# A change to a kernel

A Trainium2 kernel in raw Bass. Each change is traced through the code before it is run; then its result is given, and at the end why.

## The inputs

From the reference program:

~~~python
D_MODEL = 1024
BATCH = 1
SEQ = 256
DEPTH = 2
N_MIXERS = 2
PLE_DIM = 256
FFN_HIDDEN = ((8 * D_MODEL // 3 + 255) // 256) * 256
DA_HEADS = 8
DA_HEAD_DIM = D_MODEL // (2 * DA_HEADS)
Q_BLOCK = 128
NA_HEADS = 16
NA_HEAD_DIM = D_MODEL // NA_HEADS
GRID_W = 64
NA_KR = 8
NA_KC = 16
NORM_EPS = 1e-6
SUBLN_EPS = 1e-5
N_HEADS = 16
HEAD_DIM = D_MODEL // N_HEADS
HD = N_HEADS * HEAD_DIM
D_FF = ((8 * D_MODEL + 3 * 256 - 1) // (3 * 256)) * 256
BLOCK_Q = 128
N_A = DEPTH // 2
N_B = DEPTH - N_A
EPS = 1e-6
_drawn_inputs = setup_inputs
def setup_inputs(seed=0):
    out = dict(first_inputs(seed))
    for name, value in second_inputs(seed + 1).items():
        if name != "x":
            out[name + "_2"] = value
    return out
def setup_inputs(seed=0):
    import zlib
    import numpy as np
    out = dict(_drawn_inputs(seed))
    spreads = {}
    factors = {'norm_ple': 5.791,
     'da_lambda_k1': 8.0,
     'da_lambda_q2': 8.0,
     'na_b_qkv': 3.836,
     'attn_norm_g_2': 2.789,
     'shared_norm_g_2': 3.397,
     'shared_b_f_2': 5.372,
     'shared_k_norm_g_2': 8.0,
     'fox_q_norm_g_2': 8.0,
     'ple_norm_g_2': 8.0}
    for name, (base, spread) in spreads.items():
        noise = np.random.default_rng([zlib.crc32(name.encode()), seed]).standard_normal(out[name].shape)
        drawn = base * np.exp(spread * noise) if base else spread * noise
        out[name] = __import__('jax').numpy.asarray(drawn.astype(out[name].dtype))
    for name, factor in factors.items():
        out[name] = (out[name] * factor).astype(out[name].dtype)
    return out
~~~

## The kernel

This version passes the check below. Parts that the changes do not touch are left out, as marked.

~~~python
from contextlib import ExitStack
import math
import concourse.bass as bass
from concourse import mybir
F32 = mybir.dt.float32
F32R = mybir.dt.float32r
U16 = mybir.dt.uint16
BF16 = mybir.dt.bfloat16
ALU = mybir.AluOpType
ACT = mybir.ActivationFunctionType
AX_X = mybir.AxisListType.X
P = 128
S = 256
T = S // P
D = 1024
KB = D // P
# ... lines 17 to 29 left out
RING = 6
AHEAD = RING - 2
# ... lines 32 to 35 left out
def x_part(kb):
    return [n for n, (k0, k1) in enumerate(X_PARTS) if k0 <= kb < k1][0]
def splits(u):
    return u + 1 + min(u + 1, 2)
def landed(u):
    return 32 * (u // RING + (u % RING > 1))
LO_AHEAD = AHEAD - 1
U_QKV = 0
QK_UNITS, V_UNITS = KB // 2, KB // 4
GROUP_UNITS = QK_UNITS + V_UNITS
U_WO = U_QKV + HG * GROUP_UNITS
SIDE_SLOT = U_WO + 6
GAIN_SLOT = 14
U_GU0 = U_WO + KB
U_FFN = U_GU0 + 4
U_DOWN_LAST = U_FFN + 6 * (NG - 1)
U_PROJ = U_DOWN_LAST + 2
U_GATE = U_PROJ + 2
UNITS = U_GATE + KB
G_WO, G_DOWN, G_GATE, GROUPS = 4, 5, 6, 7
def outs(b, L, g):
    if b < 2:
        return GROUPS * L + g
    return (GROUPS - HG // 2) * L + (g // 2 if g < G_WO else g - HG // 2)
# ... lines 60 to 83 left out
    return L in (L_NA, L_SB)
# ... lines 85 to 89 left out
def steps(tables, L, s, place="front"):
# ... lines 91 to 113 left out
    if L == L_DA:
        return [(0, b, k) for b in range(2) for k in range(n)]
    return [(q, b, k) for q in range(2) for b in range(2) for k in range(n)]
def all_steps(L, s):
    return [x for place in ("front", "middle", "behind") for x in steps(PE_STEPS, L, s, place)]
def across(L, j):
    return L < L_FX and j > 0
def by_dma(L, j):
    return L in (L_NA, L_SB,) and j < HG - 1
P_TURN = count([(L, j, t) for L in range(LAYERS) for j in range(HG) for t in range(T) if by_dma(L, j)])
DVE_LEAD = 9
RS_SLOT = 6
ACROSS = count([(L, j, b) for L in range(LAYERS) for j in range(HG) for b in range(2)
                if across(L, j) and split_scores(L)])
def tiles_of(name):
    return [int(name[-1])] if name[-1] in "01" else range(T)
FORGET = {2: "flog", 3: "flogB", 5: "flogT", 6: "fcum"}
def halves_at(r):
    return (2 * r, 2 * r + 1)
def turn_events():
    ev = []
# ... lines 135 to 141 stand in the diff
            if L < L_FX and s == RS_SLOT:
                ev.append(("rs", L))
            for name, j in all_steps(L, s):
                if name.startswith("turnqk") and not across(L, j):
                    ev += [("qk", L, j, t) for t in tiles_of(name)]
                elif name == "scores1" and joined(L):
                    ev += [("s", L, j, q) for q in range(2)]
# ... lines 149 to 161 left out
EV = {x: n for n, x in enumerate(EV_LIST)}
# ... lines 163 to 172 left out
def unit_parts(L, s):
# ... lines 174 to 183 left out
    if s < U_GU0:
        return [(0, 1024, GAIN_SUB if L == L_DA else None)]
    if s < U_DOWN_LAST:
        b = s - U_GU0 if s < U_FFN else (s - U_FFN) % 6
# ... lines 188 to 190 left out
    if s < U_GATE:
        return [(0, 1024, None)]
    return [(0, 1024, GAIN_PLE[L] + s - U_GATE)]
def build(nc, a, out):
    ctx = ExitStack()
    with ctx:
# ... lines 197 to 200 left out
        def sem(name):
            return ctx.enter_context(nc.semaphore(name))
        raw = sb("raw", [P, RING, 1024])
        whi = sb("whi", [P, RING, 1024], F32R)
        wlo = sb("wlo", [P, RING, 1024], F32R)
        h = sb("h", [P, T, D])
        xhi = sb("xhi", [P, KB, S], F32R)
        xlo = sb("xlo", [P, KB, S], F32R)
        ohi = sb("ohi", [P, KB, S], F32R)
        olo = sb("olo", [P, KB, S], F32R)
# ... lines 211 to 216 left out
        qkv = sb("qkv", [P, 2, T, 768])
        qkT = sb("qkT", [P, 4, S], F32R)
        z = sb("z", [P, T, 1024])
        aT_gain = sb("aT_gain", [P, T * 1024 + GAIN_ROWS])
        aT, gain = aT_gain[:, 0:T * 1024].rearrange("p (t c) -> p t c", t=T), aT_gain[:, T * 1024:T * 1024 + GAIN_ROWS]
        bias = sb("bias", [P, T, HG, 1024])
        x_slots = aT_gain[:, 0:T * 1024].rearrange("p (k s) -> p k s", s=S)
        planes = aT[:, 0, 512:1024].bitcast(U16).rearrange("p (t h c) -> p t h c", t=T, h=2)
# ... lines 225 to 230 stand in the diff
        qk32 = fin_gain[:, :].rearrange("p (k c) -> p k c", k=4)
        ident = sb("ident", [P, P])
        spare = sb("spare", [P, D // 2])
        junk, rs_across = spare[:, :].bitcast(BF16), spare[:, 0:S]
        ss = sb("ss", [P, len(NORMS), T])
        v2 = sb("v2", [P, T])
# ... lines 237 to 255 left out
        wf = sb("wf", [P, KB, 16])
        wfg = sb("wfg", [P, KB, 16])
        wfhi = sb("wfhi", [P, KB, 16], F32R)
        wflo = sb("wflo", [P, KB, 16], F32R)
# ... lines 260 to 273 left out
        weights_in = [sem(f"weights_in{i}") for i in range(RING)]
        iota_ready, dist_ready = sem("iota_ready"), sem("dist_ready")
        part_in = [sem(f"part_in{i}") for i in range(4)]
        hi_done, lo_done, unit_done = sem("hi_done"), sem("lo_done"), sem("unit_done")
        acc_done = sem("acc_done")
        bank_out = [sem(f"bank_out{b}") for b in range(4)]
        gu_done, gu_out = sem("gu_done"), sem("gu_out")
        sig_done, gmid = sem("sig_done"), sem("gmid")
        gated = sem("gated")
        planes_ready, planes_turned = sem("planes_ready"), sem("planes_turned")
        p_planes, p_turned, p_joined = sem("p_planes"), [sem(f"p_turned{t}") for t in range(T)], sem("p_joined")
        g_joined, g_hi, g_lo = sem("g_joined"), sem("g_hi"), sem("g_lo")
        qk_hi, qk_lo, qk_bias_in = sem("qk_hi"), sem("qk_lo"), sem("qk_bias_in")
# ... lines 287 to 292 stand in the diff
        side_in, misc_in = sem("side_in"), sem("misc_in")
        side_hi, side_lo, lam_loaded = sem("side_hi"), sem("side_lo"), sem("lam_loaded")
        gains_ready = sem("gains_ready")
        consts, zero_ready = sem("consts"), sem("zero_ready")
        scaled_ready = sem("scaled_ready")
        ss_ready, rstd_ready, fin_ready = sem("ss_ready"), sem("rstd_ready"), sem("fin_ready")
        scores_done, z_ready, mx_ready, e_ready = (sem("scores_done"), sem("z_ready"), sem("mx_ready"),
                                                   sem("e_ready"))
        p_ready = sem("p_ready")
        a_ready, sp_ready, arg_ready = sem("a_ready"), sem("sp_ready"), sem("arg_ready")
        so_ready, ro_ready = sem("so_ready"), sem("ro_ready")
        rpb_load, rpb_store = sem("rpb_load"), sem("rpb_store")
        bias_ready, rpb_in = sem("bias_ready"), sem("rpb_in")
        sq_ready, sh_ready, rh_ready = sem("sq_ready"), sem("sh_ready"), sem("rh_ready")
        lam_dot, lam_exp = sem("lam_dot"), sem("lam_exp")
        wf_g, wf_hi, wf_ready = sem("wf_g"), sem("wf_hi"), sem("wf_ready")
        f_ready, f_sp, nfc_ready, nfc_store, nfc_load = (sem("f_ready"), sem("f_sp"), sem("nfc_ready"),
                                                         sem("nfc_store"), [sem(f"nfc_load{j}") for j in range(HG)])
        act_link, dve_link, pool_link = sem("act_link"), sem("dve_link"), sem("pool_link")
        out_stored = sem("out_stored")
# ... lines 313 to 322 left out
        def wait_out(eng, e):
            eng.wait_ge(turn_out[e % 2], e // 2 + 1)
        def p_source(L, j, t):
            return bias[:, t, j, :].bitcast(U16)[:, 0:8 * keys(L, t)]
        def p_target(L, t):
            return aT[:, t, :].bitcast(U16)[:, 0:8 * keys(L, t)]
        def p_halves(tile, L, t, h):
            return tile.bitcast(U16).rearrange("p (x c h) -> p x c h", c=S, h=2)[:, :, 0:keys(L, t), h]
# ... lines 331 to 350 left out
        def x_block(k0, k1):
            return x_slots[:, (k0 - 2) % KB:(k0 - 2) % KB + k1 - k0, :]
        @block.sync
        def _(sp):
            def load(u, parts, turns=0):
                if not isinstance(turns, int) or u >= RING:
                    sp.wait_ge(lo_done, turns * 6 + splits(u - RING))
                for dst, src, n in parts:
                    sp.dma_start(dst, src).then_inc(weights_in[u % RING], 16 * n)
            def rows(w, kb, c0, c1):
                return w[kb * P:(kb + 1) * P, c0:c1]
            def load_x(n):
                k0, k1 = X_PARTS[n]
                if n == 0:
                    sp.dma_start(aT_gain[:, 6 * S:T * 1024 + GAIN_ROWS], a["head"]).then_inc(x_t_in[n], 16)
                    return
                sp.dma_start(x_block(k0, k1), a["x_t"][:, k0:k1, :]).then_inc(x_t_in[n], 16)
            def load_misc(n):
                if n == 0:
                    sp.dma_start(lam_in[:, :, :].rearrange("p i c -> p (i c)"), a["lams"].to_broadcast([P, 4 * 64]))\
                        .then_inc(lam_loaded, 16)
                elif n == 7:
                    sp.dma_start(wf[:, :, :],
                                 a["shared_w_kvf_2"][:, 2 * D:2 * D + 16].rearrange("(k p) c -> p k c", p=P))\
                        .then_inc(misc_in, 16)
                    sp.dma_start(bf[:, :], a["shared_b_f_2"].rearrange("(a p) -> a p", a=1).to_broadcast([P, 16]))\
                        .then_inc(misc_in, 16)
                elif n == 8:
                    sp.dma_start(fin_gain[:, :], a["norm_final"].rearrange("(a p) -> a p", a=1).to_broadcast([P, D]))\
                        .then_inc(misc_in, 16)
            def gu_parts(L, u, b, c0):
                gate, up, at = gate_up(L)
                dst = raw[:, u % RING, :].rearrange("p (k s c) -> p s k c", k=2, s=2)
# ... lines 384 to 388 left out
            def turn_p(L, s):
                for name, j in steps(DVE_STEPS, L, s):
                    if name.startswith("planes" if L == L_NA else "post") and by_dma(L, j):
                        t = int(name[-1])
                        n = P_TURN[(L, j, t)]
                        sp.wait_ge(p_planes, n)
                        if n > T:
                            sp.wait_ge(p_joined, n - T)
                        sp.dma_start_transpose(p_target(L, t).rearrange("p (b s) -> p b s", s=P), p_source(L, j, t))\
                            .then_inc(p_turned[t], 16)
            for L in range(LAYERS):
                base = UNITS * L
                v_w = v_cols[L]
                for s in range(U_QKV, U_WO):
                    u, j, b = base + s, s // GROUP_UNITS, s % GROUP_UNITS
                    turn_p(L, s - DVE_LEAD)
                    if u < len(X_PARTS):
                        load_x(u)
                    if L == 0 and u > RING:
                        load_misc(u - RING - 1)
                    if u < 2:
                        for k in range(2):
                            sp.dma_start(raw[:, u, 512 * k:512 * k + 512], a["qk"][0, 0, b, :, 512 * k:512 * k + 512])\
                                .then_inc(part_in[2 * b + k], 16)
                    elif b < QK_UNITS:
                        load(u, [(raw[:, u % RING, :], a["qk"][L, j, b], 2)])
                    else:
                        w, at = v_w
                        kb, c = 2 * (b - QK_UNITS) + V_UNITS * 2 * (j % 2), at + j // 2 * 512
                        load(u, [(raw[:, u % RING, :].rearrange("p (k c) -> p k c", k=2),
                                  w[kb * P:(kb + 2) * P, c:c + 512].rearrange("(k p) c -> p k c", p=P), 2)])
                    if u in ROWS_BEHIND:
                        t = ROWS_BEHIND[u]
                        sp.dma_start(h[:, t, :], a["x"][0, t * P:(t + 1) * P, :]).then_inc(x_in[t], 16)
                for kb in range(KB):
                    u = base + U_WO + kb
                    turn_p(L, U_WO + kb - DVE_LEAD)
                    load(u, [(raw[:, u % RING, :], rows(wo_w[L], kb, 0, D), 2)])
                for b in range(4):
                    u = base + U_GU0 + b
                    load(u, gu_parts(L, u, b, 0))
                def turn_planes():
                    for t in range(T):
                        sp.dma_start_transpose(planes_t.rearrange("p h k s -> p (h k) s")[:, :, t * P:(t + 1) * P],
                                               planes[:, t].rearrange("p h c -> p (h c)")).then_inc(planes_turned, 16)
                def ffn_body(i, turned):
                    for b in range(4):
                        u = base + U_FFN + b
                        load(u, gu_parts(L, u, b, i * GC_COLS + GC_COLS), i)
                        if b == turned:
                            turn_planes()
                    for b in range(2):
                        u = base + U_FFN + 4 + b
                        src = down_w[L].rearrange("(g k p) c -> g k p c", k=2, p=P)[bass.ds(i, 1), b]
                        load(u, [(raw[:, u % RING, :], src.rearrange("g p c -> p (g c)"), 2)], i)
                ffn_body(0, None)
                ffn_body(1, None)
                with sp.Fori(2, NG - 1) as i:
                    ffn_body(i, 1)
                def proj_parts(u, half):
                    dst = raw[:, u % RING, :].rearrange("p (k c) -> p k c", k=2)
                    return [(dst, proj_w[L][:, half * 512:half * 512 + 512].rearrange("(k p) c -> p k c", p=P), 2)]
                for b in range(2):
                    u = base + U_DOWN_LAST + b
                    load(u, [(raw[:, u % RING, :], rows(down_w[L], 2 * (NG - 1) + b, 0, D), 2)])
                turn_planes()
                for b in range(2):
                    u = base + U_PROJ + b
# ... lines 457 to 462 stand in the diff
                sp.wait_ge(bank_out[q], outs(q, LAYERS, 0))
                sp.dma_start(out[0, t * P:(t + 1) * P, hf * 512:hf * 512 + 512],
                             h[:, t, hf * 512:hf * 512 + 512]).then_inc(out_stored, 16)
            sp.wait_ge(out_stored, 64)
        @block.gpsimd
        def _(pool):
            links = [0]
# ... lines 470 to 558 left out
            def rpb_window(t, j):
                for par in range(2):
                    b = bias[:, t, j, par * 512:par * 512 + 512].rearrange("p (r c) -> p r c", c=64)
                    last = pool.tensor_tensor(b, b, window[:, ::-1].unsqueeze(1).to_broadcast([P, 8, 64]), ALU.add)
                return last
            alibi(0)
            for L in range(LAYERS):
# ... lines 566 to 577 left out
                for s in range(U_GU0):
                    if L == L_NA and s < U_WO and s % GROUP_UNITS == 0:
                        j = s // GROUP_UNITS
                        if j >= 2:
                            pool.wait_ge(bank_out[3], outs(3, L, 2))
# ... lines 583 to 613 left out
        def _(act):
# ... lines 615 to 620 left out
            act.activation(warm[:, :], zeros_sb[:, :], ACT.Copy)
            def split(u, parts, turns=0):
                act.wait_ge(weights_in[u % RING], turns * 32 + landed(u))
                if not isinstance(turns, int) or u >= RING:
                    act.wait_ge(unit_done, turns * 6 + (u - RING + 1))
                for c0, c1, g in parts:
                    scale = 1.0 if g is None else gain[:, g:g + 1]
                    ins = act.activation(whi[:, u % RING, c0:c1], raw[:, u % RING, c0:c1], ACT.Copy, scale=scale)
                ins.then_inc(hi_done, 1)
            def split_part(u, k):
                g = GAIN_MIX[0] + 2 * u + k
                act.wait_ge(part_in[2 * u + k], 16)
                act.activation(whi[:, u, 512 * k:512 * k + 512], raw[:, u, 512 * k:512 * k + 512], ACT.Copy,
# ... lines 634 to 647 left out
            def turn_x(L, n, quarters):
                for q in quarters:
                    hf, t = halves(q)
                    e = EV[("x", L, n, q)]
                    act.wait_ge(turned, e + 1)
                    act.activation(xhi[:, 4 * hf:4 * hf + 4, t * P:(t + 1) * P],
                                   tb[e % 2][:, :].rearrange("p (k c) -> p k c", k=4), ACT.Copy).then_inc(turn_hi, 1)
            def attention(L, name, j):
# ... lines 656 to 659 left out
                if name == "evacqk":
                    if across(L, j):
                        if L == L_SB:
                            acc_wait(act, L, j, 0, GROUP_UNITS * j + QK_UNITS - 1)
                            act.activation(qk32[:, 0:2, :], acc[0][:, :].rearrange("p (c s) -> p c s", c=2), ACT.Copy)\
                                .then_inc(bank_out[0], 1)
# ... lines 666 to 674 left out
                    for t in range(T):
                        acc_wait(act, L, j, t, GROUP_UNITS * j + QK_UNITS - 1)
                        act.activation(qkv[:, B, t, 0:512], acc[t][:, :], ACT.Copy, scale=rs(L, 0, t))\
                            .then_inc(bank_out[t], 1)
                elif name.startswith("turnqk") and across(L, j):
# ... lines 680 to 683 left out
                    for b in range(2):
                        act.wait_ge(bank_out[b], GROUPS * L + j + 1)
                        for c in range(2):
                            n, src = 2 * b + c, qkv[:, B, b, c * S:(c + 1) * S]
# ... lines 688 to 690 left out
                            else:
                                ins = act.activation(qkT[:, n, :], src, ACT.Copy)
                        ins.then_inc(qk_hi, 1)
                elif name.startswith("turnqk"):
                    if L == 2 and j == 0:
                        act.wait_ge(fin_ready, T)
                    for t in tiles_of(name):
# ... lines 698 to 701 left out
                        if split_scores(L):
                            act.activation(dst, src, ACT.Copy).then_inc(turn_hi, 1)
                            continue
                        dst = qk32[:, :, t * P:(t + 1) * P]
                        if L == L_FX:
                            act.activation(dst[:, 0:2], src[:, 0:2], ACT.Copy, scale=gain[:, GAIN_Q:GAIN_Q + 1])
                            ins = act.activation(dst[:, 2:4], src[:, 2:4], ACT.Copy,
                                                 scale=gain[:, GAIN_K:GAIN_K + 1])
                        else:
                            ins = act.activation(dst, src, ACT.Copy)
# ... lines 712 to 729 left out
                elif name.startswith("join"):
# ... lines 731 to 734 left out
                    for h in range(2):
                        c = 4 * kk
                        ins = act.activation(p_halves(bias[:, t, j, :], L, t, h),
                                             p_target(L, t)[:, h * c:(h + 1) * c].rearrange("p (x c) -> p x c", c=kk),
                                             ACT.Copy)
                    ins.then_inc(p_joined, 1)
                elif name.startswith("turnp"):
# ... lines 742 to 748 left out
                    if kk == P:
                        dst = aT[:, t, :].rearrange("p (x k c) -> p x k c", k=2, c=P)[:, :, 0, :]
                        act.activation(dst, tb[e % 2][:, :].rearrange("p (x c) -> p x c", c=P), ACT.Copy)\
                            .then_inc(turn_out[e % 2], 1)
                    else:
                        act.activation(dst, tb[e % 2][:, :], ACT.Copy).then_inc(turn_out[e % 2], 1)
# ... lines 755 to 761 left out
                elif name in ("turno", "pvt"):
                    e = EV[("o", L, j)]
                    act.wait_ge(turned, e + 1)
                    act.activation(ohi[:, 2 * j:2 * j + 2, :], tb[e % 2][:, :].rearrange("p (k c) -> p k c", k=2),
                                   ACT.Copy).then_inc(turn_hi, 1)
# ... lines 767 to 769 left out
            def split_x(n):
                k0, k1 = X_PARTS[n]
                act.wait_ge(x_t_in[n], 16)
                act.activation(xhi[:, k0:k1, :], x_block(k0, k1), ACT.Copy).then_inc(x_t_hi, 1)
# ... lines 774 to 782 left out
            for L in range(LAYERS):
                base = UNITS * L
                for s in range(U_FFN):
                    if s == U_GU0:
                        turn_x(L, 1, halves_at(0))
                    elif s == U_GU0 + 1:
                        turn_x(L, 1, halves_at(1))
                    elif s == 1 and L:
                        turn_x(L, 0, halves_at(1))
# ... lines 792 to 802 left out
                    if L == 2 and s == 1:
                        act.wait_ge(bank_out[2], outs(2, L, 0))
                        act.wait_ge(bank_out[3], outs(3, L, 0))
# ... lines 806 to 808 left out
                    if s == U_GU0 + 1:
# ... lines 810 to 815 left out
                    if L == L_SB and s == 11:
                        act.wait_ge(wf_g, 1)
                        act.activation(wfhi[:, :, :], wfg[:, :, :], ACT.Copy).then_inc(wf_hi, 1)
# ... lines 819 to 830 left out
                    if s == SIDE_SLOT:
                        act.wait_ge(side_in, 16 * (L + 1))
                        act.activation(phi[:, :, :], side[:, :, :], ACT.Copy).then_inc(side_hi, 1)
# ... lines 834 to 837 left out
                act.wait_ge(unit_done, base + U_GU0 + 4)
                hidden_sig(L, 1, acc[1])
                def turn_g(g):
                    for t in range(T):
                        e = EV[("g", L, g, t)]
                        act.wait_ge(turned, e + 1)
                        act.activation(ohi[:, 0:2, t * P:(t + 1) * P],
                                       tb[e % 2][:, 0:256].rearrange("p (k c) -> p k c", k=2),
                                       ACT.Copy).then_inc(turn_hi, 1)
                def ffn_body(i, first=False, last=False):
                    for b in range(6):
                        if b == 3 and not first:
                            act.wait_ge(planes_turned, i * 32 + 32 * dma_groups(L))
                            act.wait_ge(unit_done, i * 6 + (base + U_FFN))
                            for h in range(2):
                                ins = act.activation(joined_g.bitcast(U16).rearrange("p (c h) -> p c h", h=2)[:, :, 1 - h],
                                                     planes_t[:, 1 - h].rearrange("p k s -> p (k s)"), ACT.Copy)
                            ins.then_inc(g_joined, 1)
                            act.wait_ge(g_joined, i + dma_groups(L))
                            act.activation(ghi, joined_g.rearrange("p (k s) -> p k s", k=2), ACT.Copy).then_inc(g_hi, 1)
                        if first and b == 3:
# ... lines 859 to 871 left out
                ffn_body(0, first=True)
# ... lines 873 to 875 left out
                for s in range(U_DOWN_LAST, UNITS):
                    if s in (U_PROJ + 1, U_GATE):
                        hf = s - U_PROJ - 1
                        for t in range(T):
                            if t == 0:
                                act.wait_ge(gu_done, g0 + 12 + hf)
                            else:
# ... lines 883 to 893 stand in the diff
                    acc_wait(act, L, G_GATE, q, UNITS - 1)
                    act.activation(aT[:, t, hf * 512:hf * 512 + 512], acc[q][:, :], ACT.Sigmoid,
                                   scale=rs(L, 2, t)).then_inc(gate_sig, 1)
                    if q in (1, 2) and L + 1 < LAYERS:
                        turn_x(L + 1, 0, [q - 1])
        @block.vector
        def _(dve):
# ... lines 901 to 905 left out
            def split(u, parts, turns=0):
                dve.wait_ge(hi_done, turns * 6 + splits(u))
                for c0, c1, g in parts:
                    w, hi, lo = (x[:, u % RING, c0:c1] for x in (raw, whi, wlo))
                    if g is None:
                        ins = dve.tensor_tensor(lo, w, hi.bitcast(F32), ALU.subtract)
                    else:
                        ins = dve.scalar_tensor_tensor(out=lo, in0=w, scalar=gain[:, g:g + 1],
                                                       in1=hi.bitcast(F32), op0=ALU.mult, op1=ALU.subtract)
                ins.then_inc(lo_done, 1)
            def split_part(u, k):
# ... lines 917 to 919 left out
                dve.scalar_tensor_tensor(out=lo, in0=w, scalar=gain[:, g:g + 1], in1=hi.bitcast(F32),
                                         op0=ALU.mult, op1=ALU.subtract).then_inc(lo_done, 1)
            def split_ahead(L, s):
                u = UNITS * L + s + LO_AHEAD
                if u < LAYERS * UNITS:
                    split(u, unit_parts(u // UNITS, u % UNITS))
            def lo_half(label, lo, hi, src, e, turns=0, per=0):
                dve.wait_ge(turn_hi, turns * per + SPLIT[label])
                dve.tensor_tensor(lo, src, hi.bitcast(F32), ALU.subtract).then_inc(turn_out[e % 2], 1)
            def turn_x(L, n, quarters):
                for q in quarters:
                    hf, t = halves(q)
                    e = EV[("x", L, n, q)]
                    at = (slice(None), slice(4 * hf, 4 * hf + 4), slice(t * P, (t + 1) * P))
                    lo_half(("x", L, n, q), xlo[at], xhi[at],
                            tb[e % 2][:, :].rearrange("p (k c) -> p k c", k=4), e)
            def add_to_h(L, g, last, quarters):
                for q in quarters:
# ... lines 938 to 940 left out
                    dve.tensor_tensor(hq, acc[q][:, :], hq, ALU.add).then_inc(bank_out[q], 1)
            def gated_side(L, quarters):
                for q in quarters:
# ... lines 944 to 949 left out
                    dve.tensor_tensor(h[:, t, c], h[:, t, c], aT[:, t, c], ALU.add).then_inc(bank_out[q], 1)
            def final_scaled():
                for q in range(4):
                    dve.wait_ge(bank_out[q], outs(q, 2, 0))
# ... lines 954 to 961 left out
            def scores(L, j, t):
# ... lines 963 to 1000 left out
                if L == L_FX:
# ... lines 1002 to 1004 left out
                    dve.tensor_tensor(mx[:, t, :], mx[:, t, :], fq, ALU.subtract).then_inc(mx_ready, 1)
# ... lines 1006 to 1051 left out
            def attention(L, name, j):
# ... lines 1053 to 1058 left out
                elif name in ("evacqk", "evacv"):
# ... lines 1060 to 1064 left out
                    if L == L_NA and not half:
                        dve.wait_ge(nab_in[B], 16 * (j // 2 + 1))
                        for t in range(T):
                            acc_wait(dve, L, j, t, GROUP_UNITS * j + QK_UNITS - 1)
                            dve.scalar_tensor_tensor(out=qkv[:, B, t, 0:512], in0=acc[t][:, :],
                                                     scalar=rs(L, 0, t), in1=nab[:, B, 0:512], op0=ALU.mult,
                                                     op1=ALU.add).then_inc(bank_out[t], 1)
                    elif half:
                        for t in range(T):
                            acc_wait(dve, L, j, 2 + t, GROUP_UNITS * (j + 1) - 1)
                            dst = qkv[:, :, t, 512:768]
                            src = acc[2 + t][:, :].rearrange("p (x c) -> p x c", x=2)
                            if L == L_NA:
                                for n in range(2):
                                    dve.wait_ge(nab_in[n], 16 * (j // 2 + 1))
                                dve.scalar_tensor_tensor(out=dst, in0=src, scalar=rs(L, 0, t),
                                                         in1=nab[:, :, 512:768], op0=ALU.mult,
                                                         op1=ALU.add).then_inc(bank_out[2 + t], 1)
                            else:
                                dve.tensor_scalar(dst, src, rs(L, 0, t), None, ALU.mult).then_inc(bank_out[2 + t], 1)
# ... lines 1085 to 1107 left out
                elif name == "headnorm":
                    for t in range(T):
                        dve.wait_ge(rh_ready, 2 * j + t + 1)
                        dve.tensor_tensor(qkv[:, B, t, 0:512].rearrange("p (x c) -> p x c", c=64),
                                          acc[t][:, :].rearrange("p (x c) -> p x c", c=64),
                                          r_h[:, t, :].unsqueeze(2).to_broadcast([P, 8, 64]), ALU.mult)\
                            .then_inc(bank_out[t], 1)
# ... lines 1115 to 1148 left out
            def qk_scaling(L, j):
                for b in range(2) if split_scores(L) else [1]:
                    acc_wait(dve, L, j, b, GROUP_UNITS * j + QK_UNITS - 1)
                    dst = qkv[:, j % 2, b, 0:512].rearrange("p (c s) -> p c s", c=2) if split_scores(L) else qk32[:, 2:4, :]
                    dve.tensor_tensor(dst, acc[b][:, :].rearrange("p (c s) -> p c s", c=2),
                                      rs_across.unsqueeze(1).to_broadcast([P, 2, S]), ALU.mult).then_inc(bank_out[b], 1)
# ... lines 1155 to 1174 left out
            def split_x(n):
                k0, k1 = X_PARTS[n]
                dve.wait_ge(x_t_hi, n + 1)
                dve.tensor_tensor(xlo[:, k0:k1, :], x_block(k0, k1), xhi[:, k0:k1, :].bitcast(F32), ALU.subtract)\
# ... lines 1179 to 1186 left out
            for L in range(LAYERS):
                base = UNITS * L
                for s in range(U_FFN):
                    if s == U_GU0:
                        add_to_h(L, G_WO, U_GU0 - 1, [0, 1])
                        turn_x(L, 1, [0])
                        add_to_h(L, G_WO, U_GU0 - 1, [2])
                        turn_x(L, 1, [1])
                        add_to_h(L, G_WO, U_GU0 - 1, [3])
                    if s == U_GU0 + 1:
                        turn_x(L, 1, halves_at(1))
                    if s == 1 and L:
                        turn_x(L, 0, halves_at(1))
# ... lines 1200 to 1211 left out
                    if (L, s) == (2, U_GU0 - 2):
# ... lines 1213 to 1244 left out
                    if L == L_FX and s == 4:
                        dve.wait_ge(f_sp, 1)
                        link(dve.tensor_scalar(f[:, :, :], f[:, :, :], 0.0, 1.0 / SCALE, ALU.min, ALU.mult))
                        dve.scalar_tensor_tensor(out=f2[:, :, :], in0=f2[:, :, :], scalar=1.0 / SCALE,
                                                 in1=f[:, :, :], op0=ALU.mult, op1=ALU.subtract).then_inc(f_ready, 1)
# ... lines 1250 to 1254 left out
                    if L == L_DA and s == GAIN_SLOT:
                        g2 = gain[:, GAIN_MIX[L_SB]:GAIN_MIX[L_SB] + KB]
# ... lines 1257 to 1267 left out
                    if L == L_DA and s == 5:
                        dve.wait_ge(lam_exp, 1)
                        link(dve.tensor_tensor(lam[:, 0:1], lam[:, 3:4], lam[:, 2:3], ALU.subtract))
                        link(dve.tensor_scalar(lam[:, 1:2], lam[:, 0:1], -LAM_INIT, None, ALU.add))
                    if L == L_SB and s == 8:
                        dst = wfg[:, :, :].rearrange("p k (j q b) -> p q k j b", q=2, b=2)
                        src = wf[:, :, :].rearrange("p k (j b q) -> p q k j b", q=2, b=2)
                        gg = gain[:, GAIN_SHARED:GAIN_SHARED + KB].unsqueeze(2).unsqueeze(3).to_broadcast([P, KB, 4, 2])
# ... lines 1276 to 1278 left out
                    if L == L_SB and s == 13:
                        dve.wait_ge(wf_hi, 1)
                        dve.tensor_tensor(wflo[:, :, :], wfg[:, :, :], wfhi[:, :, :].bitcast(F32), ALU.subtract)\
                            .then_inc(wf_ready, 1)
                    if s == SIDE_SLOT:
                        dve.wait_ge(side_hi, L + 1)
                        dve.tensor_tensor(plo[:, :, :], side[:, :, :], phi[:, :, :].bitcast(F32), ALU.subtract)\
# ... lines 1286 to 1294 left out
                def ffn_body(i, peeled, first=False):
                    for b in range(6):
                        if b == 3 and first:
                            turn_g(0)
                        elif b == 3:
                            dve.wait_ge(g_hi, i + dma_groups(L))
                            dve.tensor_tensor(glo, joined_g.rearrange("p (k s) -> p k s", k=2), ghi.bitcast(F32),
                                              ALU.subtract).then_inc(g_lo, 1)
# ... lines 1303 to 1310 left out
                            split_ahead(L, U_FFN + 6 * i + b)
                        else:
                            split(base + U_FFN + b + LO_AHEAD, unit_parts(L, U_FFN + b + LO_AHEAD), i)
                ffn_body(0, False, first=True)
                with dve.Fori(1, NG - 2) as i:
                    ffn_body(i, False)
                ffn_body(NG - 2, True)
# ... lines 1318 to 1325 stand in the diff
                    turn_x(L + 1, 0, [0])
                    gated_side(L, [2])
                    turn_x(L + 1, 0, [1])
                    gated_side(L, [3])
                else:
                    gated_side(L, range(4))
        @block.tensor
        def _(pe):
# ... lines 1334 to 1338 left out
            def three(dst, xh, xl, wh, wl, first, last):
                pe.matmul(dst, xh, wh, start=first, stop=False)
# ... lines 1341 to 1345 left out
            def wide_unit(L, s, kb, xh, xl, first, last, g, turns=0):
                u = UNITS * L + s
                ready(u, turns)
                for b in range(4):
                    half, t = halves(b)
                    cols = slice(half * 512, half * 512 + 512)
                    if first and outs(b, L, g):
                        pe.wait_ge(bank_out[b], outs(b, L, g))
                    ins = three(acc[b][:, :], xh[:, kb, t * P:(t + 1) * P], xl[:, kb, t * P:(t + 1) * P],
                                whi[:, u % RING, cols], wlo[:, u % RING, cols], first, last)
                    if last and b < 3:
                        ins.then_inc(acc_done, 1)
                    if b == 1 and U_WO <= s < U_GU0:
                        middle(L, s)
                ins.then_inc(unit_done, 1)
            def wide_last(L, s, kb, xh, xl, g, behind):
                ready(UNITS * L + s + 1)
                for b in range(4):
                    half, t = halves(b)
                    cols = slice(half * 512, half * 512 + 512)
                    for k in range(2):
                        u = UNITS * L + s + k
                        ins = three(acc[b][:, :], xh[:, kb + k, t * P:(t + 1) * P], xl[:, kb + k, t * P:(t + 1) * P],
                                    whi[:, u % RING, cols], wlo[:, u % RING, cols], False, k == 1)
# ... lines 1370 to 1374 left out
            def x_wait(L, n, s, first, t):
                if (L, n) != (0, 0) and s in (first, first + 2):
                    wait_out(pe, EV[("x", L, n, (2 if s > first else 0) + t)])
            def first_pair(L, n, s, behind):
                wait_out(pe, EV[("x", L, n, 0)])
                for t in range(T):
                    if t:
                        wait_out(pe, EV[("x", L, n, t)])
                    if GROUPS * L and n == 0:
                        pe.wait_ge(bank_out[t], GROUPS * L)
                    for b in range(2):
# ... lines 1386 to 1388 left out
                        for k in range(2):
                            ins = three(acc[t][:, :], xhi[:, 2 * b + k, t * P:(t + 1) * P],
                                        xlo[:, 2 * b + k, t * P:(t + 1) * P], whi[:, u % RING, 512 * k:512 * k + 512],
                                        wlo[:, u % RING, 512 * k:512 * k + 512], b == 0 and k == 0, False)
# ... lines 1393 to 1396 left out
            def qkv_unit(L, s):
# ... lines 1398 to 1405 left out
                kb = 2 * b if not half else 2 * (b - QK_UNITS) + V_UNITS * 2 * (j % 2)
                first, last = kb == 0, kb == KB - 2
                for t in range(T):
                    bank = 2 * half + t
                    x_wait(L, 0, s, 0, t)
                    if first and outs(bank, L, j):
                        pe.wait_ge(bank_out[bank], outs(bank, L, j))
                    for k in range(2):
# ... lines 1414 to 1418 left out
                        ins = three(acc[bank][:, :], xhi[:, kb + k, t * P:(t + 1) * P],
                                    xlo[:, kb + k, t * P:(t + 1) * P], whi[:, u % RING, cols],
                                    wlo[:, u % RING, cols], first and k == 0, last and k == 1)
# ... lines 1422 to 1426 left out
            def across_unit(L, s, j, b):
                u, first, last = UNITS * L + s, b == 0, b == QK_UNITS - 1
                for bank in range(2):
                    if first:
                        pe.wait_ge(bank_out[bank], outs(bank, L, j))
                    for k in range(2):
                        for c in range(2):
                            w0, dst = 512 * k + 256 * bank + P * c, acc[bank][:, c * S:(c + 1) * S]
                            wh, wl = whi[:, u % RING, w0:w0 + P], wlo[:, u % RING, w0:w0 + P]
                            xh, xl = xhi[:, 2 * b + k, :], xlo[:, 2 * b + k, :]
                            pe.matmul(dst, wh, xh, start=first and k == 0 and c == 0, stop=False)
# ... lines 1438 to 1442 left out
            def gu_unit(L, s, b, turns=0):
                u = UNITS * L + s
                ready(u, turns)
                for t in range(T):
                    dst = acc[t][:, :] if s < U_FFN else sc[:, t, :]
                    x_wait(L, 1, s, U_GU0, t)
# ... lines 1449 to 1453 left out
                    for k in range(2):
                        ins = three(dst, xhi[:, 2 * b + k, t * P:(t + 1) * P],
                                    xlo[:, 2 * b + k, t * P:(t + 1) * P],
                                    whi[:, u % RING, 512 * k:512 * k + 512],
                                    wlo[:, u % RING, 512 * k:512 * k + 512], b == 0 and k == 0, b == 3 and k == 1)
# ... lines 1459 to 1461 left out
            def proj_unit(L, s, half):
                u = UNITS * L + s
                ready(u)
                for t in range(T):
# ... lines 1466 to 1471 left out
                    for k in range(2):
                        ins = three(sc[:, t, :], phi[:, k, t * P:(t + 1) * P], plo[:, k, t * P:(t + 1) * P],
                                    whi[:, u % RING, 512 * k:512 * k + 512],
                                    wlo[:, u % RING, 512 * k:512 * k + 512], k == 0, k == 1)
# ... lines 1476 to 1483 left out
            def turn_x(L, n, quarters, h_ready):
                for q in quarters:
                    hf, t = halves(q)
                    e = EV[("x", L, n, q)]
                    use(e)
                    h_ready(q)
                    turn(e, [h[:, t, (4 * hf + k) * P:(4 * hf + k + 1) * P] for k in range(4)])
            def attention(L, name, j):
# ... lines 1492 to 1495 left out
                if name.startswith("turnqk"):
                    for t in tiles_of(name):
                        e = EV[("qk", L, j, t)]
                        use(e)
                        pe.wait_ge(bank_out[t], GROUPS * L + j + 1)
                        turn(e, [qkv[:, B, t, k * P:(k + 1) * P] for k in range(4)])
                elif name.startswith("scores"):
                    for tt in range(T):
                        if across(L, j) and split_scores(L):
                            pe.wait_ge(qk_lo, ACROSS[(L, j, tt)])
                        elif across(L, j):
                            pe.wait_ge(bank_out[tt], GROUPS * L + j + 1)
# ... lines 1508 to 1553 left out
                elif name in ("pv0", "pv1"):
# ... lines 1555 to 1557 left out
                    for kt in range(T):
                        pe.wait_ge(bank_out[2 + kt], outs(2 + kt, L, j) + 1)
                    for n, (q, b, k) in enumerate(p_blocks(L, t)):
                        c = b * P
                        ins = pe.matmul(tb[e % 2][:, c:c + P], aT[:, t, n * P:(n + 1) * P],
                                        qkv[:, B, k, 512 + c:512 + c + P], start=(k == 0), stop=(k == T - 1))
                    ins.then_inc(turned, 1)
                elif name == "pvt":
# ... lines 1566 to 1574 left out
                    for kt in range(T):
                        pe.wait_ge(bank_out[2 + kt], outs(2 + kt, L, j) + 1)
                    for b in range(2):
                        for k in range(T):
                            t0 = 0 if keys(L, 0) == S or k == 0 else 1
                            for q in range(2):
                                n, c = 4 * q + 2 * b + k, 512 + b * P + 64 * q
                                ins = pe.matmul(tb[e % 2][64 * q:64 * q + 64, b * S + t0 * P:b * S + S],
                                                qkv[:, B, k, c:c + 64], p_t[:, t0:T, n * P:(n + 1) * P],
# ... lines 1584 to 1597 left out
            def down_unit(L, s, b, g, first, last, turns=0):
# ... lines 1599 to 1606 left out
                wide_unit(L, s, b, gh, gl, first, last, G_DOWN, turns)
# ... lines 1608 to 1612 left out
            for L in range(LAYERS):
                def h_start(q, L=L):
                    pe.wait_ge(bank_out[q], outs(q, L, 0))
                def h_ffn(q):
                    pe.wait_ge(bank_out[q], outs(q, L, G_WO + 1))
                def behind_wo(b, k):
                    if (b, k) in ((2, 1), (3, 1)):
                        turn_x(L, 1, [b - 2], h_ffn)
                def behind_gate(b, k):
                    if L + 1 < LAYERS and (b, k) in ((2, 1), (3, 1)):
                        turn_x(L + 1, 0, [b - 2], lambda q: h_start(q, L + 1))
                for s in range(U_FFN):
                    if L == L_FX and s in FORGET:
                        e = EV[(FORGET[s], L)]
                        use(e)
                        if FORGET[s] == "flog":
# ... lines 1629 to 1631 left out
                            for kb in range(KB):
                                ins = three(tb[e % 2][0:16, 0:S], wfhi[:, kb, :], wflo[:, kb, :], xhi[:, kb, :],
                                            xlo[:, kb, :], kb == 0, kb == KB - 1)
# ... lines 1635 to 1650 left out
                    if s == 0 and L:
                        first_pair(L, 0, s, lambda: turn_x(L, 0, halves_at(1), h_start))
                    elif s == U_GU0:
                        first_pair(L, 1, s, lambda: turn_x(L, 1, halves_at(1), h_ffn))
                    elif s == 1 and L or s in (U_GU0 + 1, U_WO + KB - 1):
# ... lines 1656 to 1658 left out
                    elif s < U_WO + KB - 2:
                        kb = s - U_WO
                        wait_out(pe, EV[("o", L, kb // 2)])
                        wide_unit(L, s, kb, ohi, olo, kb == 0, False, G_WO)
                    elif s < U_GU0:
                        wait_out(pe, EV[("o", L, HG - 1)])
                        wide_last(L, s, KB - 2, ohi, olo, G_WO, behind_wo)
                    else:
                        gu_unit(L, s, s - U_GU0)
                    for name, j in steps(PE_STEPS, L, s, "behind"):
                        attention(L, name, j)
                def ffn_body(i, first=False, last=False):
                    for b in range(4):
                        gu_unit(L, U_FFN + b, b, i)
                        if first and b == 1:
                            turn_g(L, 0)
                    for b in range(2):
                        if last and b == 1:
                            turn_g(L, NG - 1)
                        down_unit(L, U_FFN + 4 + b, b, 0 if first else None, first and b == 0, False, i)
                ffn_body(0, first=True)
                with pe.Fori(1, NG - 2) as i:
                    ffn_body(i)
                ffn_body(NG - 2, last=True)
                for b in range(2):
# ... lines 1684 to 1694 stand in the diff
        'na_w_qkv', 'na_b_qkv', 'na_rpb', 'na_w_o', 'ffn_w_gate', 'ffn_w_up', 'ffn_w_down', 'ple_w_proj', 'ple_w_gate',
        'sb_w_qkv_2', 'sb_w_o_2', 'shared_w_kvf_2', 'shared_b_f_2', 'fox_w_o_2', 'ffn_w_gu_2', 'ffn_w_d_2',
        'ple_w_gate_2', 'ple_w_proj_2']
def layouts(inputs):
    import numpy as _np
    def transposed(m):
        return m.T.reshape(-1, P, m.shape[0]).transpose(1, 0, 2)
# ... lines 1702 to 1733 left out
~~~

## The check

Each version is built for the chip and then run in the instruction-level simulator with its race detector on. The run must end, and the outputs must be finite and agree with the reference within bounds. A version can fail by a data race, a semaphore race, a deadlock, NaN or inf, wrong values, a read of memory that it has not written, or a refusal by the build. The simulator fills memory that was never written with NaN and refuses most reads of bytes that still belong to an earlier tile.

## Change 1, to the kernel above

~~~diff
--- before.py
+++ after.py
@@ -135,7 +135,7 @@
     for L in range(LAYERS):
         for s in range(UNITS):
             for n, first in enumerate((0, U_GU0, U_GATE - 1)):
-                if s in (first, first + 1) and (L, n) != (0, 0):
+                if s in (first, first + 1) and (L, n) != (0, 0) and (n, s) != (2, U_GATE):
                     ev += [("x", L, n, q) for q in halves_at(s - first)]
             if L == L_FX and s in FORGET:
                 ev.append((FORGET[s], L))
@@ -225,6 +225,10 @@
         planes_t = aT[:, 1, 512:1024].bitcast(U16).rearrange("p (h k s) -> p h k s", h=2, k=2)
         halves_16 = aT[:, 1, 0:512].bitcast(U16).rearrange("p (t c h) -> p t c h", t=T, h=2)
         joined_g = z[:, 0, 0:512]
+        h_spare = qkv[:, :, :, :].rearrange("p b t c -> p (b t c)")
+        h_planes = h_spare[:, 0:1024].bitcast(U16).rearrange("p (t h c) -> p t h c", t=T, h=2)
+        h_turned = h_spare[:, 1024:2048].bitcast(U16).rearrange("p (h k s) -> p h k s", h=2, k=4)
+        h_joined = h_spare[:, 2048:3072]
         o = sb("o", [P, T, 256])
         nab = sb("nab", [P, 2, 768])
         fin_gain = sb("fin_gain", [P, D])
@@ -287,6 +291,7 @@
         proj_out, gate_sig = sem("proj_out"), sem("gate_sig")
         turned = sem("turned")
         turn_hi = sem("turn_hi")
+        h_cut, h_turn_in, h_join, h_hi, h_lo = sem("h_cut"), sem("h_turn_in"), sem("h_join"), sem("h_hi"), sem("h_lo")
         turn_out = [sem(f"turn_out{b}") for b in range(2)]
         x_in, nab_in = [sem(f"x_in{t}") for t in range(T)], [sem(f"nab_in{i}") for i in range(2)]
         x_t_in, x_t_hi, x_t_lo = [sem(f"x_t_in{n}") for n in range(len(X_PARTS))], sem("x_t_hi"), sem("x_t_lo")
@@ -457,6 +462,11 @@
                     load(u, proj_parts(u, b))
                 for kb in range(KB):
                     u = base + U_GATE + kb
+                    if kb == KB - 1:
+                        sp.wait_ge(h_cut, L + 1)
+                        for t in range(T):
+                            sp.dma_start_transpose(h_turned.rearrange("p h k s -> p (h k) s")[:, :, t * P:(t + 1) * P],
+                                                   h_planes[:, t].rearrange("p h c -> p (h c)")).then_inc(h_turn_in, 16)
                     load(u, [(raw[:, u % RING, :], rows(pgate_w[L], kb, 0, D), 2)])
             for q in range(4):
                 hf, t = halves(q)
@@ -883,11 +893,20 @@
                                 act.wait_ge(unit_done, base + U_PROJ + hf + 1)
                             act.activation(z[:, t, hf * 512:hf * 512 + 512], sc[:, t, :], ACT.Copy)\
                                 .then_inc(proj_out, 1)
-                    if s in (U_GATE - 1, U_GATE):
-                        turn_x(L, 2, halves_at(s - U_GATE + 1))
+                    if s == U_GATE - 1:
+                        turn_x(L, 2, halves_at(0))
                     split_ahead(L, s)
                     if s == U_GATE:
                         norm(L, 2)
+                    if s == U_GATE + 1:
+                        act.wait_ge(h_turn_in, 32 * (L + 1))
+                        for h2 in range(2):
+                            ins = act.activation(h_joined.bitcast(U16).rearrange("p (c h) -> p c h", h=2)[:, :, h2],
+                                                 h_turned[:, h2].rearrange("p k s -> p (k s)"), ACT.Copy)
+                        ins.then_inc(h_join, 1)
+                        act.wait_ge(h_join, L + 1)
+                        act.activation(xhi[:, 4:8, :], h_joined.rearrange("p (k s) -> p k s", k=4), ACT.Copy)\
+                            .then_inc(h_hi, 1)
                 act.wait_ge(rstd_ready, NORM[(L, 2)])
                 for q in range(4):
                     hf, t = halves(q)
@@ -1318,8 +1337,18 @@
                 for s in range(U_DOWN_LAST, UNITS):
                     if s == U_PROJ:
                         add_to_h(L, G_DOWN, U_PROJ - 1, range(4))
-                    if s in (U_GATE - 1, U_GATE):
-                        turn_x(L, 2, halves_at(s - U_GATE + 1))
+                    if s == U_GATE - 1:
+                        turn_x(L, 2, halves_at(0))
+                        for q in (2, 3):
+                            dve.wait_ge(bank_out[q], outs(q, L, G_DOWN) + 1)
+                        for h2 in range(2):
+                            ins = dve.tensor_copy(h_planes[:, :, h2, :], h[:, :, 512:1024].bitcast(U16)
+                                                  .rearrange("p t (c h) -> p t c h", h=2)[:, :, :, h2])
+                        ins.then_inc(h_cut, 1)
+                    if s == U_GATE + 2:
+                        dve.wait_ge(h_hi, L + 1)
+                        dve.tensor_tensor(xlo[:, 4:8, :], h_joined.rearrange("p (k s) -> p k s", k=4),
+                                          xhi[:, 4:8, :].bitcast(F32), ALU.subtract).then_inc(h_lo, 1)
                     split_ahead(L, s)
                 if L + 1 < LAYERS:
                     gated_side(L, [0, 1])
@@ -1684,11 +1713,14 @@
                     down_unit(L, U_DOWN_LAST + b, b, NG - 1, False, b == 1)
                 for b in range(2):
                     proj_unit(L, U_PROJ + b, b)
-                    turn_x(L, 2, halves_at(b), lambda q: pe.wait_ge(bank_out[q], outs(q, L, G_DOWN + 1)))
+                    if b == 0:
+                        turn_x(L, 2, halves_at(b), lambda q: pe.wait_ge(bank_out[q], outs(q, L, G_DOWN + 1)))
                 for kb in range(KB - 2):
-                    if kb in (0, 4):
+                    if kb == 0:
                         for q in range(2):
-                            wait_out(pe, EV[("x", L, 2, q + (2 if kb else 0))])
+                            wait_out(pe, EV[("x", L, 2, q)])
+                    elif kb == 4:
+                        pe.wait_ge(h_lo, L + 1)
                     wide_unit(L, U_GATE + kb, kb, xhi, xlo, kb == 0, False, G_GATE)
                 wide_last(L, U_GATE + KB - 2, KB - 2, xhi, xlo, G_GATE, behind_gate)
 _INS = ['x', 'norm_final', 'da_w_qkv', 'da_w_o',
~~~

### Trace

1. The diff, hunk by hunk.
 - `turn_events`: drops events `("x", L, 2, 2)` and `("x", L, 2, 3)`, those with `(n, s) == (2, U_GATE)`.
 - Views: `h_planes`, `h_turned` and `h_joined` are laid over `qkv`.
 - Five semaphores: `h_cut, h_turn_in, h_join, h_hi, h_lo`.
 - SP: two transposing DMAs before the load of `U_GATE + 7`.
 - Act: loses the second `turn_x(L, 2, ...)`; at `U_GATE + 1` joins the planes and writes `xhi[:, 4:8]`.
 - DVE: loses the same `turn_x`; cuts h into planes at `U_GATE - 1` and writes `xlo[:, 4:8]` at `U_GATE + 2`.
 - PE: no transposes of quarters 2 and 3; `kb == 4` waits on `h_lo`.

2. Event list. For n = 2, `first` is `U_GATE - 1`; s = `U_GATE - 1` still gives q = 0, 1, and s = `U_GATE` now gives nothing. PE, Act and DVE each keep only `halves_at(0)` for n = 2, so the three users agree with the list. Two events fewer per layer shift each later number by an even amount, so the `e % 2` banks alternate as before. `SPLIT` is built in lines left out, so its derivation cannot be read. Printed waits on `turned`, `turn_out` and `turn_hi` all go through `EV` or `SPLIT`; no printed constant names the old count.

3. View sizes. `qkv` is [P, 2, 2, 768], or 3072 words per partition. `h_planes`: words 0..1023, 2048 u16 = 2 × 2 × 512. `h_turned`: words 1024..2047, 2048 u16 = 2 × 4 × 256. `h_joined`: words 2048..3071, 1024 words = 4 × 256. They tile `qkv` exactly, do not overlap, and need no new space.

4. The cut. `h[:, :, 512:1024].bitcast(U16)` is [P, 2, 1024]; the rearrange gives [P, 2, 512, 2], and index h2 leaves [P, 2, 512], the shape of `h_planes[:, :, h2, :]`. VectorE computes in fp32, and integers below 2^24 are exact by the Trainium skill's VectorE page, so every u16 survives. Both operands are in SBUF.

5. Is h final when cut? Quarters 2 and 3 are hf = 1, columns 512..1023 of t = 0 and 1. `add_to_h(L, G_DOWN, ...)` writes them at `U_PROJ` and increments `bank_out[q]`. `pe.wait_ge(bank_out[q], outs(q, L, G_DOWN + 1))` was the old wait. With HG = 4 (D = 1024, 256 columns per group), `outs(2, L, 5)` is 5L + 3, so the new wait is for 5L + 4, equal to `outs(2, L, 6)`. It also covers the VectorE read-after-write that the DRAIN would not. `gated_side`, the next printed write of h, comes after the loop, later on DVE.

6. Transposes. For each t the source is [128 partitions of s, 1024 columns (h c)], eight blocks of 128. The destination `p (h k) s` has 8 blocks of 128 columns at offset t·128. Block h·4 + k, partition p, column s receives plane h of h[s, 512 + 128k + p]. That is the wanted xT block 4 + k. The existing `turn_planes` has the same form with k = 2. Dtype is 2-byte, the issuer is SP, and the destination is SBUF at multiples of 256 bytes. All printed transposes are issued on SP, so no second transpose stream arises.

7. Completion. `h_turn_in` gains 32 per layer, and Act waits for `32 * (L + 1)`, all of both DMAs. Could layer L + 1's increments meet layer L's wait? They follow `h_cut` at L + 2, which DVE reaches after `h_hi` of layer L, itself after Act's wait. Closed.

8. The join. `h_joined.bitcast(U16)` with `(c h)` has c = 1024; plane h2 goes to half h2, matching the cut. Source [P, 1024] matches. `h_join` is on the second copy and waited for at L + 1 before the fp32 read; ScalarE is strict FIFO. The destination `xhi[:, 4:8, :]` and the source are both 4 × 256. u16 to u16 with Copy is exact for these magnitudes, as the existing join relies on.

9. Overwriting `xhi` and `xlo`. FFN matmuls read them last in gu units before `U_DOWN_LAST`. Before its write Act has done `split_ahead(L, U_GATE + 1)`, unit `U_GATE + 5`, which waits `unit_done` through `U_GATE - 1`, after all those readers. DVE writes `xlo` after `h_hi`, inheriting that order. Gate units 0..3 read only blocks 0..3, so they do not meet the new writes while running.

10. Reading the new operands. PE at `kb == 4` waits `h_lo >= L + 1`; `h_lo` follows `h_hi`, so both tensors are ready. Units kb = 5 and the `wide_last` pair come later on PE. Units 0..3 use quarters 0 and 1, still waited through `EV`.

11. Are attention's uses of `qkv` over before DVE's cut? PE's reads (`turnqk`, `pv`) precede its W_o and down matmuls, whose `acc_done` gates `add_to_h` (the wait itself is in lines left out, but it produces the sums). Act's across reads end in `qk_hi` before the scores on PE. So DVE's cut is after them, SP's DMA is after `h_cut`, and Act's join is after the DMA.

12. And the next layer's writes into `qkv`? Where they write `qkv`, Act's `evacqk` and DVE's `evacqk`, `qk_scaling` and `evacv` wait for the next layer's accumulators through `acc_wait`, and DVE's `headnorm` waits for `rh_ready`, which follows them; PE issues those after `h_lo`. By then DVE has read `h_joined`, Act has read `h_turned`, and the DMA has read `h_planes`. Closed. No printed Pool line touches `qkv`.

13. Could SP's wait on `h_cut` starve the ring? Before it, SP has issued loads through `U_GATE + 6`, whose slot wait needs lo split `U_GATE + 0`, done by DVE at s = `U_GATE - 3`. `h_cut` needs DVE at `U_GATE - 1`, including quarters 0 and 1 of `turn_x`, which need `proj_unit` 0 and Act's `turn_x`. None needs unit `U_GATE + 7`. Act there splits `U_GATE + 3`, already loaded.

14. Could Act's and DVE's waits form a cycle? Act at `U_GATE + 1` splits `U_GATE + 5` and then waits for the DMAs. DVE at `U_GATE` and `U_GATE + 1` splits lo units `U_GATE + 3` and `U_GATE + 4`, whose hi parts Act made earlier. At `U_GATE + 2` it waits `h_hi`, then splits `U_GATE + 5`, whose hi part preceded `h_hi`. PE runs kb 0..3 on finished units and needs nothing past `h_lo` for them. Act's split of `U_GATE + 6` waits unit `U_GATE` done, which needs only quarters 0 and 1. No cycle.

15. Waits removed with PE's second `turn_x`: those on `bank_out[2]` and `bank_out[3]`. The gate's first `wide_unit` waits `outs(b, L, G_GATE)` on every bank anyway, the same value. The next x event's `use(e)` falls back on events q = 0, 1, completed by Act and DVE at `U_GATE - 1`.

16. Weighing: sizes, plane order, counts and orderings all close. The riskiest access is the reuse of `qkv` for planes and DMA output, closed by `pe.wait_ge(h_lo, L + 1)` ahead of the next layer's accumulators and by `sp.wait_ge(h_cut, L + 1)` ahead of the DMA. What remains is the unseen construction of `SPLIT` and the builder's treatment of the two-row bitcast of h. The forecast is a pass.

Verdict before the run: it passes the check (chance of passing: 87 in 100).

### Result

The version failed with a data race.

~~~text
RaceCondition: Single-core race (core 0)
READ(h) without proper synchronization with prior op WRITE(h) which is DVE instruction #412, but this READ is only synchronized with DVE instructions through #411.
Prior Instruction I-3626 : DVE TensorTensor wait:S[acc_done]>=12 out=[dt.float32@h_set+512:[[2048, 128], [1, 512]]] in=[dt.float32@acc2_set:[[512, 128], [1, 512]], dt.float32@h_set+512:[[2048, 128], [1, 512]]] op=AluOpType.add  update:S[bank_out2]++1
Current Instruction I-1695 : ACT Activation wait:S[ss_ready]>=4 out=[dt.bfloat16@spare_set:[[1024, 128], [1, 1024]], dt.float32@ss_set+4:[[26, 128], [1, 1]]] in=[dt.float32@h_set:[[2048, 128], [1, 1024]], 0, 1, 0] func=ActivationFunctionType.Square  update:S[ss_ready]++1
~~~

## Trying a fix

The message pairs DVE #412, the `add_to_h` sum over `h_set+512` from `acc2` that increments `bank_out2`, with an ACT Square over all 1024 columns of `h`, whose own wait is only `ss_ready>=4`. Its output `ss_set+4` is likely norm 2, t = 0: `norm(L, 2)` at L = 0. Formerly Act's second `turn_x(L, 2, ...)` preceded it, waiting on `turned` for quarters 2 and 3, which PE turned only after `bank_out[2]` and `bank_out[3]`. The change removed that call; quarters 0 and 1 order Act only through #411. Step 15 followed the lost waits for PE alone. A repair must order Act behind both sums; t = 1 likewise needs quarter 3. Waiting directly before the norm restores this without the transposes. The target `outs(q, L, G_DOWN) + 1` is 5L + 4.

~~~diff
--- before.py
+++ after.py
@@ -898,4 +898,6 @@
                     split_ahead(L, s)
                     if s == U_GATE:
+                        for q in (2, 3):
+                            act.wait_ge(bank_out[q], outs(q, L, G_DOWN) + 1)
                         norm(L, 2)
                     if s == U_GATE + 1:
~~~

Both waits are met only once DVE has finished quarters 2 and 3 at `U_PROJ`, so both rows of `h` are final for the norm. The next increments of these banks come from `gated_side`, behind Act's `gate_sig`, so no uncounted increment races. DVE's sums do not depend on Act at `U_GATE`, hence no cycle. The left-out uses of `qkv` and the construction of `SPLIT` could still hide a second fault, but a pass is likely. Chance of passing: 84 in 100.

The patched version passed the check.

The run confirms that the two waits order the norm behind the sums; the patched version was not run on a chip. It cures the fault and keeps the DMA path. The t = 0 Square also waits for quarter 3's sum, which it does not read, as it did before the change. The body of `norm` is left out; that the Square belongs to `norm(L, 2)` is read from `ss_set+4`, and the pass with the waits placed there bears it out. The forecast's "behind Act's `gate_sig`" is a guess: the waits inside `gated_side` are left out. No run tested either wait alone.

## Why change 1 failed

The deciding rule comes from the message and from the Trainium skill's architecture page: engines run independently, and unsynchronised access by two of them to the same memory is a real hazard. A reader needs a wait on its own engine, direct or inherited, that follows the writer's completion.

Before the change Act inherited that order from `act.wait_ge(turned, e + 1)`.

On a chip, an early Square would sum stale columns and spoil the norm; how often timing would allow that is not run.

The trace in hindsight. Step 15 went wrong. It closed the lost waits because the gate's first `wide_unit` waits for every bank. That orders PE's later work; nothing makes Act's norm wait for it.

Step 1 noted only that Act "loses the second `turn_x`". No step asked what on Act came next, though the hunk prints `norm(L, 2)` directly under the removed call and `split_ahead(L, s)`. At `U_GATE` that split waits for `unit_done` through unit `U_GATE - 2`, which is the first `proj_unit`, and the projection copy waits through unit `U_GATE - 1`. No printed line ties either to the additions of quarters 2 and 3 to `h`.

Step 5 made the same check for DVE's cut, but did not extend it to the other reader of `h`, so step 16's "orderings all close" was false. The patched version gives that reader the wait that step 5 had worked out for DVE.

To carry over. When a change removes a block that waited on a semaphore, list on each engine that lost it the later reads and writes that relied on that wait indirectly, and find for each one another wait on that same engine, direct or inherited, that still orders it behind the access it must follow.
